# A change to a kernel

A Trainium2 kernel in raw Bass. Each change is traced through the code before it is run; then its result is given, and at the end why.

## The inputs

From the reference program:

~~~python
D_MODEL = 1024
BATCH = 1
SEQ = 256
DEPTH = 2
CHUNK = 64
N_MIXERS = 2
POOL_WINDOWS = (2, 4, 8, 16)
N_POOL_GROUPS = len(POOL_WINDOWS)
POOL_GROUP_DIM = D_MODEL // N_POOL_GROUPS
HEAD_DIM = 64
N_HEADS = D_MODEL // HEAD_DIM
Q_BLOCK = 128
D_FF_DENSE = ((8 * D_MODEL // 3 + 127) // 128) * 128
N_EXPERTS = 8
TOP_K = 2
D_FF_EXPERT = 7 * D_MODEL // 2
RMS_EPS = 1e-6
N_POOL_LAYERS = (DEPTH + 1) // 2
N_ATTN_LAYERS = DEPTH // 2
N_DENSE_LAYERS = (DEPTH + 1) // 2
N_MOE_LAYERS = DEPTH // 2
NEG_INF = -1e30
kernel_name = "hybrid_pool_fox_moe_trunk"
_drawn_inputs = setup_inputs
def setup_inputs(seed: int = 0) -> dict:
    key = jax.random.key(seed)
    ks = jax.random.split(key, 16)
    D, H = D_MODEL, N_HEADS
    def nrm(k, shape, fan_in):
        return jax.random.normal(k, shape, jnp.float32) * (fan_in ** -0.5)
    x = jax.random.normal(ks[0], (BATCH, SEQ, D), jnp.float32)
    norm_g = 1.0 + 0.05 * jax.random.normal(ks[1], (DEPTH, 4, D), jnp.float32)
    pool_w = nrm(ks[2], (N_POOL_LAYERS, N_POOL_GROUPS, POOL_GROUP_DIM, POOL_GROUP_DIM), POOL_GROUP_DIM)
    pool_scale = 1.0 + 0.1 * jax.random.normal(ks[3], (N_POOL_LAYERS, D), jnp.float32)
    attn_w_in = nrm(ks[4], (N_ATTN_LAYERS, D, 3 * D + H), D)
    attn_b_f = 3.0 + 0.5 * jax.random.normal(ks[5], (N_ATTN_LAYERS, H), jnp.float32)
    attn_w_out = nrm(ks[6], (N_ATTN_LAYERS, D, D), D)
    ffn_w_gate = nrm(ks[7], (N_DENSE_LAYERS, D, D_FF_DENSE), D)
    ffn_w_up = nrm(ks[8], (N_DENSE_LAYERS, D, D_FF_DENSE), D)
    ffn_w_down = nrm(ks[9], (N_DENSE_LAYERS, D_FF_DENSE, D), D_FF_DENSE)
    moe_w_router = nrm(ks[10], (N_MOE_LAYERS, D, N_EXPERTS), D)
    moe_w_gate = nrm(ks[11], (N_MOE_LAYERS, N_EXPERTS, D, D_FF_EXPERT), D)
    moe_w_up = nrm(ks[12], (N_MOE_LAYERS, N_EXPERTS, D, D_FF_EXPERT), D)
    moe_w_down = nrm(ks[13], (N_MOE_LAYERS, N_EXPERTS, D_FF_EXPERT, D), D_FF_EXPERT)
    return {"x": x, "norm_g": norm_g, "pool_w": pool_w, "pool_scale": pool_scale,
            "attn_w_in": attn_w_in, "attn_b_f": attn_b_f, "attn_w_out": attn_w_out,
            "ffn_w_gate": ffn_w_gate, "ffn_w_up": ffn_w_up, "ffn_w_down": ffn_w_down,
            "moe_w_router": moe_w_router, "moe_w_gate": moe_w_gate,
            "moe_w_up": moe_w_up, "moe_w_down": moe_w_down}
def setup_inputs(seed=0):
    import zlib
    import numpy as np
    out = dict(_drawn_inputs(seed))
    spreads = {}
    factors = {}
    for name, (base, spread) in spreads.items():
        noise = np.random.default_rng([zlib.crc32(name.encode()), seed]).standard_normal(out[name].shape)
        drawn = base * np.exp(spread * noise) if base else spread * noise
        out[name] = __import__('jax').numpy.asarray(drawn.astype(out[name].dtype))
    for name, factor in factors.items():
        out[name] = (out[name] * factor).astype(out[name].dtype)
    return out
~~~

## The kernel

This version passes the check below. Parts that the changes do not touch are left out, as marked.

~~~python
from contextlib import ExitStack
import numpy as np
import concourse.bass as bass
from concourse import mybir
P = 128
D = 1024
KB = D // P
T = 256
TB = T // P
HALF = 512
POOL_WINDOWS = (2, 4, 8, 16)
POOL_G = len(POOL_WINDOWS)
H = 16
HD = D // H
LO_ROW = 64
F_DENSE = 2816
FG = 256
N_FG = F_DENSE // FG
E = 8
F_EXP = 3584
N_EG = F_EXP // HALF
EPS = 1e-6
NEG_INF = -1e30
UNIT = 2048
RAW_SLOTS = 7
EXTRA_SLOTS = 4
SPLIT_SLOTS = 3
FFN_U0 = 1
V_U0 = FFN_U0 + 3 * N_FG
QK_U0 = V_U0 + 4
OUT_U0 = QK_U0 + H // 2
MOE_U0 = OUT_U0 + 4
ROUND_UNITS = 6 * N_EG
PAIRS = E // 2
X_PAIRS = 4
CAP = 128
CAP_B = 64
N_BG = 4
ELEMENTWISE = N_EG + N_BG
EXPERT_RING = [*range(11), *range(10), *range(11), *range(9), 10]
assert len(EXPERT_RING) == ROUND_UNITS
SELECT_STEPS = 10
C_IDENT = 0
C_ONES = 128
C_TRIS = 256
C_MASK = 384
C_IOTA = 768
C_ALL = 896
WARM_START = 24
WARM = (32, 30, 10, 12, 28, 4)
# ... lines 51 to 75 left out
def trunk(nc, x_d, norm_g, pool_w, pool_scale, w_in, b_f, w_out, ffn_gate, ffn_up, ffn_down,
# ... lines 77 to 81 left out
    ALU = mybir.AluOpType
    ACT = mybir.ActivationFunctionType
    AX = mybir.AxisListType
    with ExitStack() as ctx:
        def sb(name, shape, dt=f32):
            return ctx.enter_context(nc.sbuf_tensor(name, shape, dt))
        def sem(name):
            return ctx.enter_context(nc.semaphore(name))
# ... lines 90 to 96 left out
        with nc.sbuf_tensor("o_hi", [P, KB, T], f32r) as o_hi:
            pass
        y = sb("y", [P, TB, D])
        with nc.sbuf_tensor("gain", [P, 2, D], f32) as gain:
# ... lines 101 to 112 left out
        with nc.sbuf_tensor("small_w", [P, KB, H + E], f32) as small_w:
# ... lines 114 to 120 left out
        with nc.sbuf_tensor("bands", [P, POOL_G, 3 * P], f32) as bands, \
                nc.sbuf_tensor("scale", [P, D], f32) as scale:
            pass
        with ExitStack() as attn:
            def sa(name, shape, dt=f32):
                return attn.enter_context(nc.sbuf_tensor(name, shape, dt))
            qk = sa("qk", [P, 2 * T])
            logit = sa("logit", [P, 2, 3 * P])
            pT = sa("pT", [P, 2, 3 * P])
# ... lines 130 to 165 left out
        bank = [ctx.enter_context(nc.psum_tensor(f"bank{i}", [P, HALF], f32)) for i in range(8)]
# ... lines 167 to 170 left out
        lo_ready = sem("lo_ready")
        unit_used = sem("unit_used")
        b_used = sem("b_used")
        h_b_done = sem("h_b_done")
# ... lines 175 to 206 left out
        v_done = sem("v_done")
        q_done = sem("q_done")
        k_done = sem("k_done")
        s_psum = sem("s_psum")
        mx_done = sem("mx_done")
# ... lines 212 to 240 left out
        for u in range(MOE_U0):
            on_slot[u % RAW_SLOTS] += 32 if QK_U0 <= u < OUT_U0 else 16
            landed.append(on_slot[u % RAW_SLOTS])
        def moe_slot(j):
            place = EXPERT_RING[j % ROUND_UNITS]
            return (MOE_U0 + place) % RAW_SLOTS if place < RAW_SLOTS else place
        def moe_landed(p, j):
            s, places = moe_slot(j), [moe_slot(i) for i in range(ROUND_UNITS)]
            here = 16 * places.count(s)
            before = on_slot[s] if s < RAW_SLOTS else 0
            upto = places[:j % ROUND_UNITS + 1].count(s)
            return p * (2 * here) + (before + here * (j // ROUND_UNITS) + 16 * upto)
        def moe_last(j):
            return max(i for i in range(j - ROUND_UNITS, j) if moe_slot(i) == moe_slot(j))
        def raw_slot(s):
            return raw[:, s, :] if s < RAW_SLOTS else raw_extra[:, s - RAW_SLOTS, :]
        landed += [moe_landed(0, j) for j in range(SPLIT_SLOTS)]
        def u_gate(g):
            return FFN_U0 + (0 if g == 0 else 3 * g - 1 + 0)
        def u_up(g):
            return u_gate(g) + 1
        def u_down(g):
            return FFN_U0 + (3 * g + 4 if g < N_FG - 1 else 3 * g + 2)
        def j_gate(g):
            return 0 if g == 0 else 6 * g - 2
        def j_up(g):
            return j_gate(g) + 2
        def j_down(g):
            return 6 * g + 8 if g < N_EG - 1 else 6 * g + 4
        def b_cols(s):
            return D if s < N_BG - 1 else HALF
        def j_gate_b(s):
            return ROUND_UNITS + (0, 8, 20, 32)[s]
        def j_up_b(s):
            return ROUND_UNITS + (4, 12, 24, 34)[s]
        def j_down_b(s):
            return ROUND_UNITS + (16, 28, 36, 40)[s]
        def units_b(s):
            return 4 if s < N_BG - 1 else 2
        def used_b(p, j):
            return p * (2 * ROUND_UNITS) + 2 * (j - ROUND_UNITS + 1)
        def sq_at(n, tb):
            if n == 0:
                return tb + 1
            if n == 7:
                return 20 + 2 * tb + 2
            before, pre = 2 + 6 * ((n - 1) // 2), n % 2 == 0
            if n in (3, 4):
                return before + (4 + tb + 1 if pre else 2 * tb + 2)
            return before + 3 * tb + (3 if pre else 2)
        def slot_of(u):
            return u % RAW_SLOTS if u < MOE_U0 else moe_slot(u - MOE_U0)
        def blocks_of(slot, n):
            return slot.rearrange("p (b n) -> p b n", n=n)
        def part(t, s, n):
            return blocks_of(t[:, s, :], n)
        def input_part(t, phase, b):
            if phase == 0:
                return t[:, 2 * b:2 * b + 2, :]
            return t[:, 4 * (b % 2):4 * (b % 2) + 4, (b // 2) * P:(b // 2 + 1) * P]
        def bank_blocks(phase, b):
            return bank[b][:, :].rearrange("p (b n) -> p b n", n=T if phase == 0 else P)
        block = ctx.enter_context(nc.Block())
        @block.sync
        def _(sp):
            def rows(w, first, blocks, col, n):
                return w[first * P:(first + blocks) * P, col:col + n].rearrange("(b p) n -> p b n", p=P)
            def load(u, src, n):
                if u >= RAW_SLOTS:
                    sp.wait_ge(lo_ready, u - RAW_SLOTS + 1)
                sp.dma_start(part(raw, u % RAW_SLOTS, n), src).then_inc(raw_in[u % RAW_SLOTS], 16)
# ... lines 312 to 336 left out
            for j in range(H // 2):
                u = QK_U0 + j
                sp.wait_ge(lo_ready, u - RAW_SLOTS + 1)
                for i in range(2):
# ... lines 341 to 344 left out
            def matrix(w, e):
                return w[0, bass.ds(e, 1), :, :].rearrange("a k n -> (a k) n")
            def raw_free(p, j):
                pair, at = divmod(j, 2 * ROUND_UNITS)
                if at < ROUND_UNITS:
                    sp.wait_ge(lo_ready, p * ROUND_UNITS + (pair * ROUND_UNITS + MOE_U0 + at + 1))
                else:
                    sp.wait_ge(b_used, p * (2 * ROUND_UNITS) + (pair * 2 * ROUND_UNITS + used_b(0, at)))
            def load_e(p, j, src, n):
                s = moe_slot(j)
                if moe_last(j) >= 0:
                    raw_free(p, moe_last(j))
                elif EXPERT_RING[j] < RAW_SLOTS:
                    sp.wait_ge(lo_ready, MOE_U0 - RAW_SLOTS + EXPERT_RING[j] + 1)
                else:
                    sp.wait_ge(*[(unit_used, OUT_U0 + 1), (unit_used, MOE_U0), (x_done, 6),
                                 (x_done, 6)][EXPERT_RING[j] - RAW_SLOTS])
                sp.dma_start(blocks_of(raw_slot(s), n), src).then_inc(raw_in[s], 16)
# ... lines 363 to 375 left out
            def expert_b(p, e):
                gate_e, up_e, down_e = matrix(moe_gate, e), matrix(moe_up, e), matrix(moe_down, e)
                for s in range(-1, N_BG):
                    if s < N_BG - 1:
                        n, blocks = b_cols(s + 1), KB // units_b(s + 1)
                        for u in range(units_b(s + 1)):
                            load_e(p, j_gate_b(s + 1) + u, rows(gate_e, blocks * u, blocks, (s + 1) * D, n), n)
                        for u in range(units_b(s + 1)):
                            load_e(p, j_up_b(s + 1) + u, rows(up_e, blocks * u, blocks, (s + 1) * D, n), n)
                    if s >= 0:
                        for u in range(units_b(s)):
                            load_e(p, j_down_b(s) + u, rows(down_e, KB * s + 2 * u, 2, 0, D), D)
            def of_table(at):
                return sp.value_load(rtab_i[0:1, bass.ds(at, 1)], min_val=0, max_val=E - 1)
# ... lines 390 to 396 left out
            for tb in range(TB):
                for half in range(2):
                    cols = slice(half * HALF, (half + 1) * HALF)
                    sp.wait_ge(x_done, 2 * 3 + 2 * tb + half + 1)
                    sp.dma_start(out_d[0, tb * P:(tb + 1) * P, cols], x[:, tb, cols]).then_inc(out_in, 16)
            sp.wait_ge(out_in, 16 * 2 * TB)
        @block.scalar
        def _(sc):
            def split_hi(slot, source, arrived, used):
                sc.wait_ge(raw_in[source], arrived)
                if used is not None:
                    sc.wait_ge(unit_used, used)
                nc.scalar.activation(w_hi[:, slot, :], raw_slot(source), ACT.Copy).then_inc(hi_ready, 1)
            def hi(u):
                split_hi(u % SPLIT_SLOTS, slot_of(u), landed[u],
                         u - SPLIT_SLOTS + 1 if u >= SPLIT_SLOTS else None)
            def squares(n, tb):
                if n:
                    sc.wait_ge(x_done, n - 2 + tb + 1)
                nc.scalar.activation(xn[:, tb, :], x[:, tb, :], ACT.Square,
                                     accum_out=sums[:, n, tb, 0:1]).then_inc(sq_done, 1)
            def post_squares(n, tb, source, ready, squared, after=None):
                sc.wait_ge(*ready)
                for half in range(2):
                    if half == 1 and after is not None:
                        sc.wait_ge(yg_done, after)
                    nc.scalar.activation(squared(tb, half), source(tb, half), ACT.Square,
                                         accum_out=sums[:, n, tb, half:half + 1]).then_inc(sq_done, 1)
            def in_xn(tb, half):
                return xn[:, tb, half * HALF:(half + 1) * HALF]
            def in_v(tb, half):
                return v[:, tb, half * HALF:(half + 1) * HALF]
            def in_bank(tb, half):
                return bank[2 * tb + half][:, :]
            def in_y(tb, half):
                return y[:, tb, half * HALF:(half + 1) * HALF]
            def input_hi(phase, blocks=range(TB)):
                for b in [2 * tb + i for tb in blocks for i in range(2)]:
                    sc.wait_ge(tr_done, 4 * phase + b + 1)
                    nc.scalar.activation(input_part(h_hi, phase, b), bank_blocks(phase, b),
                                         ACT.Copy).then_inc(h_hi_done, 1)
# ... lines 438 to 453 left out
            def silu_group(q, used):
                sc.wait_ge(unit_used, used)
                if q is not None:
                    sc.wait_ge(act_done, q)
                nc.scalar.activation(silu[:, :], bank[0][:, :], ACT.Silu).then_inc(silu_done, 1)
            def aT_high(hi_count, q):
                sc.wait_ge(aT_psum, q)
                nc.scalar.activation(aT_hi[:, :], bank[2][:, :],
                                     ACT.Copy).then_inc(aT_hi_done, 1)
            hi(3)
            silu_group(None, u_gate(0) + 1)
            for g in range(N_FG):
                if g < N_FG - 1:
# ... lines 467 to 469 left out
                    if g > 0:
                        sc.wait_ge(unit_used, u_down(g - 1) + 1)
                    aT_high(g + 1, g + 1)
                    hi(u_down(g) + 1)
                else:
                    hi(V_U0)
                    sc.wait_ge(unit_used, u_down(g - 1) + 1)
                    aT_high(g + 1, g + 1)
                    hi(V_U0 + 1)
            def ffn_out(tb, half):
                return bank[4 + 2 * tb + half][:, :]
            post_squares(3, 0, ffn_out, (y0_psum, 2), in_xn, after=3)
            post_squares(3, 1, ffn_out, (unit_used, V_U0), in_xn)
            squares(4, 0)
            input_hi(2, [0])
# ... lines 485 to 487 left out
            hi(V_U0 + 3)
            hi(QK_U0)
            sc.wait_ge(fz_done, 1)
            nc.scalar.activation(fe[:, :], fe[:, :], ACT.Exp, scale=-1.0).then_inc(fe_done, 1)
            sc.wait_ge(fe_done, 1)
            nc.scalar.activation(fl[:, :], fe[:, :], ACT.Ln, bias=1.0).then_inc(fl_done, 1)
            for half in range(2):
                sc.wait_ge(unit_used, V_U0 + 2 * half + 2)
                for tb in range(TB):
                    nc.scalar.activation(v[:, tb, half * HALF:(half + 1) * HALF], bank[4 + 2 * half + tb][:, :],
                                         ACT.Copy).then_inc(v_done, 1)
                if half == 0:
                    hi(QK_U0 + 1)
            def pT_copy(j):
                for i in range(2):
                    sc.wait_ge(pT_psum, 2 * j + i + 1)
                    if j > 0:
                        sc.wait_ge(o_psum, j)
                    nc.scalar.activation(pT[:, i, :], bank[4 + i][:, 0:3 * P], ACT.Copy).then_inc(pT_done, 1)
            def out_hi(j):
                sc.wait_ge(o_psum, j + 1)
                nc.scalar.activation(o_hi[:, j, :], bank[6][:, 0:T], ACT.Copy).then_inc(o_hi_done, 1)
            for j in range(H // 2):
                hi(QK_U0 + j + 2)
                sc.wait_ge(unit_used, QK_U0 + j + 1)
                if j > 0:
                    sc.wait_ge(s_psum, 2 * j)
                nc.scalar.activation(qk[:, 0:T], bank[0][:, 0:T], ACT.Copy, scale=HD ** -0.5).then_inc(q_done, 1)
                if j > 0:
                    pT_copy(j - 1)
# ... lines 518 to 528 left out
            def attn_out(tb, half):
                return bank[(1, 2, 3, 7)[2 * tb + half]][:, :]
            post_squares(5, 0, attn_out, (y0_psum, 3), in_xn, after=7)
            squares(6, 0)
            post_squares(5, 1, attn_out, (unit_used, MOE_U0), in_xn, after=9)
            input_hi(3, [0])
            squares(6, 1)
# ... lines 536 to 540 left out
            def he_hi(p, ahead=0):
                for i in range(2):
                    sc.wait_ge(he_psum, p * 3 + (3 * ahead + i + 1))
                    nc.scalar.activation(h_hi[:, 4 * i:4 * i + 4, 0:P], bank_blocks(3, 6 + i),
                                         ACT.Copy).then_inc(he_hi_done, 1)
# ... lines 546 to 548 left out
            with sc.Fori(0, pairs) as p:
                def hi_e(j):
                    split_hi((MOE_U0 + j) % SPLIT_SLOTS, moe_slot(j),
                             moe_landed(p, j if j < ROUND_UNITS else j + ROUND_UNITS),
                             p * ROUND_UNITS + (MOE_U0 + j - SPLIT_SLOTS + 1))
                def used(j):
                    return p * ROUND_UNITS + (MOE_U0 + j + 1)
# ... lines 556 to 558 left out
                for g in range(N_EG):
                    if g < N_EG - 1:
# ... lines 561 to 566 left out
                        if g > 0:
                            sc.wait_ge(unit_used, used(j_down(g - 1) + 1))
                        aT_high(p * N_EG + (N_FG + g + 1), q0 + (g + 1))
                        hi_e(j_down(g))
                        hi_e(j_down(g) + 1)
                    else:
                        hi_e(j_down(g))
                        hi_e(j_down(g) + 1)
                        sc.wait_ge(unit_used, used(j_down(g - 1) + 1))
                        aT_high(p * N_EG + (N_FG + g + 1), q0 + (g + 1))
                sc.wait_ge(he_psum, p * 3 + 3)
                nc.scalar.activation(h_b[:, :, :], bank[6][:, :].rearrange("p (k c) -> p k c", c=CAP_B),
                                     ACT.Copy).then_inc(h_b_done, 1)
                sc.wait_ge(unit_used, used(ROUND_UNITS - 1))
                nc.scalar.activation(ye[:, 0:HALF], bank[4][:, :], ACT.Copy).then_inc(ye_act, 1)
                for s in range(N_BG):
# ... lines 583 to 601 left out
        def _(ve):
            steps = [0]
            def link(ins):
                steps[0] += 1
                ins.then_inc(dve, 1)
                ve.wait_ge(dve, steps[0])
            def split_lo(slot, source, ready):
                ve.wait_ge(hi_ready, ready)
                nc.vector.tensor_tensor(w_lo[:, slot, :], raw_slot(source), w_hi[:, slot, :].bitcast(f32),
                                        ALU.subtract).then_inc(lo_ready, 1)
            def lo(u):
                split_lo(u % SPLIT_SLOTS, slot_of(u), u + 1)
# ... lines 614 to 635 left out
            def gain_landed(n):
                if n < 2:
                    ve.wait_ge(gain_first[n], 16)
                else:
                    ve.wait_ge(gain_in[n % 2], 16 * (n // 2))
            def norm_x(n, tb):
                gain_landed(n)
                nc.vector.scalar_tensor_tensor(xn[:, tb, :], x[:, tb, :], rstd[:, n, tb:tb + 1],
                                               gain[:, n % 2, :], ALU.mult, ALU.mult).then_inc(xn_done, 1)
            def add_normed(n, tb, scaled):
                nc.vector.scalar_tensor_tensor(x[:, tb, :], scaled[:, tb, :], rstd[:, n, tb:tb + 1], x[:, tb, :],
                                               ALU.mult, ALU.add).then_inc(x_done, 1)
            def scale_bank(n, tb, to, source, ready, beside):
# ... lines 649 to 653 left out
                for half in (1, 0):
                    cols = slice(half * HALF, (half + 1) * HALF)
                    if beside and half == 0:
                        ve.wait_ge(sq_done, sq_at(n, tb) - 1)
                    nc.vector.tensor_tensor(to[:, tb, cols], source(tb, half), gain[:, n % 2, cols],
                                            ALU.mult).then_inc(yg_done, 1)
                yg[0] += 2
            def scaled_ready():
                ve.wait_ge(yg_done, yg[0])
            yg = [0]
            def input_lo(phase, blocks=range(TB)):
                for b in [2 * tb + i for tb in blocks for i in range(2)]:
                    ve.wait_ge(h_hi_done, 4 * phase + b + 1)
                    nc.vector.tensor_tensor(input_part(h_lo, phase, b), bank_blocks(phase, b),
                                            input_part(h_hi, phase, b).bitcast(f32),
                                            ALU.subtract).then_inc(h_lo_done, 1)
# ... lines 670 to 676 left out
            def pooled(tb):
                ve.wait_ge(*((y0_psum, 1), (unit_used, 1))[tb])
                for half in range(2):
                    cols = slice(half * HALF, (half + 1) * HALF)
                    nc.vector.tensor_tensor(y[:, tb, cols], bank[4 + 2 * tb + half][:, :], scale[:, cols],
                                            ALU.mult).then_inc(y_done, 1)
            def pooled_gain(tb):
                ve.wait_ge(y_done, 2 * tb + 2)
                nc.vector.tensor_tensor(xn[:, tb, :], y[:, tb, :], gain[:, 1, :], ALU.mult).then_inc(yg_done, 1)
                yg[0] += 1
# ... lines 687 to 702 left out
            lo(2)
            root(2, 1)
            norm_x(2, 1)
            input_lo(1, [1])
            for i, (wide, at, n) in enumerate(((wf2, 0, H), (wr2, H, E))):
                ve.wait_ge(small_hi, i + 1)
                nc.vector.tensor_tensor(wide[:, :, n:2 * n], small_w[:, :, at:at + n], wide[:, :, 0:n].bitcast(f32),
                                        ALU.subtract).then_inc(small_lo, 1)
            def gated(q, used):
                ve.wait_ge(silu_done, q)
                ve.wait_ge(unit_used, used)
                ve.wait_ge(aT_psum, q - 1) if not isinstance(q, int) or q > 1 else None
                nc.vector.tensor_tensor(act[:, :], silu[:, :], bank[1][:, :], ALU.mult).then_inc(act_done, 1)
            def aT_low(q):
                ve.wait_ge(aT_hi_done, q)
                nc.vector.tensor_tensor(aT_lo[:, :], bank[2][:, :], aT_hi[:, :].bitcast(f32),
                                        ALU.subtract).then_inc(aT_lo_done, 1)
            lo(3)
            gated(1, u_up(0) + 1)
            for g in range(N_FG):
                if g < N_FG - 1:
                    lo(u_up(g + 1))
                    lo(u_down(g))
                    aT_low(g + 1)
                    lo(u_down(g) + 1)
                    gated(g + 2, u_up(g + 1) + 1)
                else:
                    lo(V_U0)
                    aT_low(g + 1)
                    lo(V_U0 + 1)
            def ffn_out(tb, half):
                return bank[4 + 2 * tb + half][:, :]
            scale_bank(3, 0, y, ffn_out, (y0_psum, 2), True)
            root(3, 0)
            scaled_ready()
            add_normed(3, 0, y)
            scale_bank(3, 1, y, ffn_out, None, False)
            root(4, 0)
            norm_x(4, 0)
            root(3, 1)
            input_lo(2, [0])
            scaled_ready()
            add_normed(3, 1, y)
            root(4, 1)
            norm_x(4, 1)
            input_lo(2, [1])
            lo(V_U0 + 2)
            lo(V_U0 + 3)
            ve.wait_ge(small_in, 48)
            ve.wait_ge(f_psum, 1)
            link(nc.vector.tensor_scalar(fz[:, :], bank[2][0:H, 0:T], bf[:, 0:1], None, ALU.add))
            nc.vector.scalar_tensor_tensor(fe[:, :], fz[:, :], -1.0, fz[:, :], ALU.mult, ALU.max).then_inc(fz_done, 1)
            link(nc.vector.tensor_scalar(fz[:, :], fz[:, :], -1.0, 0.0, ALU.mult, ALU.max))
            lo(QK_U0)
            ve.wait_ge(fl_done, 1)
            link(nc.vector.tensor_tensor(fz[:, :], fz[:, :], fl[:, :], ALU.add))
            nc.vector.tensor_tensor_scan(ncT[:, :], fz[:, :], fz[:, :], 0.0, ALU.add, ALU.bypass).then_inc(dve, 1)
            steps[0] += 1
            nc.vector.memset(ncT2[:, :].bitcast(f32), 0.0).then_inc(dve, 1)
            steps[0] += 1
            ve.wait_ge(dve, steps[0])
            link(nc.vector.tensor_copy(ncT2[0:H, :], ncT[:, :]))
            nc.vector.tensor_tensor(ncT2[LO_ROW:LO_ROW + H, :], ncT[:, :], ncT2[0:H, :].bitcast(f32),
                                    ALU.subtract).then_inc(ncT_done, 1)
            lo(QK_U0 + 1)
            def out_lo(j):
                ve.wait_ge(o_hi_done, j + 1)
                nc.vector.tensor_tensor(o_lo[:, j, :], bank[6][:, 0:T], o_hi[:, j, :].bitcast(f32),
                                        ALU.subtract).then_inc(o_lo_done, 1)
            for j in range(H // 2):
                ve.wait_ge(q_done, j + 1)
                if j > 0:
                    ve.wait_ge(s_psum, 2 * j)
                nc.vector.tensor_copy(qk[:, T:2 * T], bank[0][:, T:2 * T]).then_inc(k_done, 1)
                lo(QK_U0 + j + 2)
                for i in range(2):
                    ve.wait_ge(s_psum, 2 * j + i + 1)
                    if j > 0:
                        ve.wait_ge(pT_psum, 2 * (j - 1) + i + 1)
                    for b in range(TB):
                        step = nc.vector.tensor_tensor_reduce(
                            out=logit[:, i, b * P:(2 * b + 1) * P], in0=bank[1 + i][:, b * P:(2 * b + 1) * P],
                            in1=consts[:, C_MASK + b * P:C_MASK + (2 * b + 1) * P], scale=1.0, scalar=NEG_INF,
                            op0=ALU.add, op1=ALU.max, accum_out=mx[:, j, 2 * i + b:2 * i + b + 1])
                    link(step)
                    nc.vector.tensor_scalar(nmx[:, j, 2 * i:2 * i + 2], mx[:, j, 2 * i:2 * i + 2], -1.0, None,
                                            ALU.mult).then_inc(mx_done, 1)
                if j > 0:
                    out_lo(j - 1)
                for i in range(2):
                    ve.wait_ge(exp_done, 4 * j + 2 * i + 2)
                    link(nc.vector.reciprocal(rden[:, j, 2 * i:2 * i + 2], den[:, j, 2 * i:2 * i + 2]))
                    for b in range(TB):
                        lt = logit[:, i, b * P:(2 * b + 1) * P]
                        step = nc.vector.tensor_scalar(lt, lt, rden[:, j, 2 * i + b:2 * i + b + 1], None, ALU.mult)
                    step.then_inc(p_done, 1)
            out_lo(H // 2 - 1)
            for i in range(2):
                lo(OUT_U0 + 2 + i)
            def attn_out(tb, half):
                return bank[(1, 2, 3, 7)[2 * tb + half]][:, :]
            scale_bank(5, 0, v, attn_out, (y0_psum, 3), True)
            root(5, 0)
            scaled_ready()
            add_normed(5, 0, v)
            root(6, 0)
            norm_x(6, 0)
            scale_bank(5, 1, v, attn_out, (unit_used, MOE_U0), True)
            root(5, 1)
            scaled_ready()
            add_normed(5, 1, v)
            input_lo(3, [0])
            root(6, 1)
            norm_x(6, 1)
            input_lo(3, [1])
            for j in range(2):
                lo(MOE_U0 + j)
            iota = consts[:, C_IOTA:C_IOTA + P]
            iota8 = consts[:, C_IOTA:C_IOTA + E]
            tie, key, place, small, base, cap, big, incl, more, shift, first = (ctab[:, i, :] for i in range(11))
            nc.vector.tensor_scalar(tie, iota8, -1.0, float(E), ALU.mult, ALU.add)
            link(nc.vector.tensor_scalar(first, iota8, 0.0, float(2 * T * E), ALU.is_equal, ALU.mult))
            link(nc.vector.tensor_tensor(tie, tie, first, ALU.add))
            link(nc.vector.tensor_scalar(iota_b[:, :], iota, float(CAP_B), float(-CAP_B), ALU.is_ge, ALU.mult))
            link(nc.vector.tensor_tensor(iota_b[:, :], iota_b[:, :], iota, ALU.add))
            ve.wait_ge(lgT_psum, 1)
            nc.vector.tensor_copy(lgT, bank[4][0:E, 0:T]).then_inc(lgT_done, 1)
            ve.wait_ge(lg_psum, 1)
            link(nc.vector.tensor_copy(lg[:, :, :], bank[5][:, 0:TB * E].rearrange("p (b e) -> p b e", e=E)))
            for tb in range(TB):
                step = nc.vector.max(top[:, tb, :], lg[:, tb, :])
            link(step)
            for tb in range(TB):
                step = nc.vector.max_index(topi[:, tb, :], top[:, tb, :], lg[:, tb, :])
            link(step)
            link(nc.vector.tensor_copy(topf[:, :, :], topi[:, :, 0:2]))
            nc.vector.tensor_tensor(gtmp[:, :, 0:1], top[:, :, 1:2], top[:, :, 0:1], ALU.subtract).then_inc(gap_done, 1)
            for tb in range(TB):
                for i in range(2):
                    step = nc.vector.tensor_scalar(m12[:, tb, i, :], iota8, topf[:, tb, i:i + 1], None, ALU.is_equal)
            link(step)
            nc.vector.tensor_tensor(mboth[:, :, :], m12[:, :, 0, :], m12[:, :, 1, :], ALU.add).then_inc(m_done, 1)
            ve.wait_ge(gexp_done, 1)
            link(nc.vector.tensor_scalar(gtmp[:, :, 2:3], gtmp[:, :, 1:2], 1.0, None, ALU.add))
# ... lines 847 to 910 left out
            def he_lo(p, ahead=0):
                for i in range(2):
                    ve.wait_ge(he_hi_done, p * 2 + (2 * ahead + i + 1))
                    nc.vector.tensor_tensor(h_lo[:, 4 * i:4 * i + 4, 0:P], bank_blocks(3, 6 + i),
                                            h_hi[:, 4 * i:4 * i + 4, 0:P].bitcast(f32),
                                            ALU.subtract).then_inc(he_lo_done, 1)
# ... lines 917 to 920 left out
            with ve.Fori(0, pairs) as p:
                def lo_e(j):
                    split_lo((MOE_U0 + j) % SPLIT_SLOTS, moe_slot(j), p * ROUND_UNITS + (MOE_U0 + j + 1))
                def used(j):
                    return p * ROUND_UNITS + (MOE_U0 + j + 1)
                def accumulate(scattered):
                    for tb in range(TB):
                        for half in range(2):
                            cols = slice(half * HALF, (half + 1) * HALF)
                            ve.wait_ge(sc_psum, scattered + (2 * tb + half + 1))
                            nc.vector.tensor_tensor(y[:, tb, cols], y[:, tb, cols], bank[4 + 2 * tb + half][:, :],
                                                    ALU.add).then_inc(acc_done, 1)
                q0 = p * ELEMENTWISE + N_FG
# ... lines 934 to 936 left out
                for g in range(N_EG):
# ... lines 938 to 947 left out
                    else:
                        lo_e(j_down(g))
                        lo_e(j_down(g) + 1)
                        aT_low(p * N_EG + (N_FG + g + 1))
                ve.wait_ge(unit_used, used(ROUND_UNITS - 1))
                nc.vector.tensor_copy(ye[:, HALF:D], bank[5][:, :]).then_inc(ye_dve, 1)
                ve.wait_ge(acc_done, p * 8 + 2)
# ... lines 955 to 980 left out
            for tb in range(TB):
                for half in range(2):
                    cols = slice(half * HALF, (half + 1) * HALF)
                    nc.vector.scalar_tensor_tensor(x[:, tb, cols], xn[:, tb, cols], rstd[:, 7, tb:tb + 1],
                                                   x[:, tb, cols], ALU.mult, ALU.add).then_inc(x_done, 1)
        @block.tensor
        def _(pe):
            mm = nc.tensor.matmul
            def three(out, a_hi, a_lo, b_hi, b_lo, first, last):
                mm(out, a_hi, b_hi, start=first, stop=False)
                mm(out, a_hi, b_lo, start=False, stop=False)
                return mm(out, a_lo, b_hi, start=False, stop=last)
            def keep_warm(n, source=ident, to=bank[0]):
                for _ in range(n):
                    mm(to[:, 0:P], source, source, start=True, stop=True)
            def weights(u, n):
                s = u % SPLIT_SLOTS
                pe.wait_ge(lo_ready, u + 1)
                return part(w_hi, s, n), part(w_lo, s, n)
            def input_transposed(phase, tb):
                pe.wait_ge(xn_done, 2 * phase + tb + 1)
                for i in range(2):
                    for k in range(4):
                        c = (4 * i + k) * P
                        step = nc.tensor.transpose(bank[2 * tb + i][:, k * P:(k + 1) * P], xn[:, tb, c:c + P],
                                                   ident)
                    step.then_inc(tr_done, 1)
            def three_t(to, wide, n):
                for k in range(KB):
                    step = three(to, wide[:, k, 0:n], wide[:, k, n:2 * n], h_hi[:, k, :], h_lo[:, k, :],
                                 k == 0, k == KB - 1)
                return step
# ... lines 1013 to 1016 left out
            def pool_first(k):
                mm(bank[k // 2][:, (k % 2) * T:(k % 2 + 1) * T], xn[:, 0, k * P:(k + 1) * P], bands[:, k // 2, 0:T],
                   start=True, stop=False)
            def pool_second(k):
                return mm(bank[k // 2][:, (k % 2) * T + P:(k % 2 + 1) * T], xn[:, 1, k * P:(k + 1) * P],
                          bands[:, k // 2, T:T + P], start=False, stop=True)
# ... lines 1023 to 1030 left out
            for tb in range(TB):
                tok = slice(tb * P, (tb + 1) * P)
                for g in range(POOL_G):
# ... lines 1034 to 1036 left out
                    for i in range(2):
                        k = 2 * g + i
                        step = three(to, h_hi[:, k, tok], h_lo[:, k, tok], hi[:, k, :], lo[:, k, :], i == 0, i == 1)
                step.then_inc((y0_psum, unit_used)[tb], 1)
            pe.wait_ge(consts_in, 16)
            keep_warm(WARM[0])
            def ffn_in(u, to, blocks=range(TB)):
                hi, lo = weights(u, FG)
                for tb in blocks:
                    tok = slice(tb * P, (tb + 1) * P)
                    for k in range(KB):
                        step = three(to[:, tb * FG:(tb + 1) * FG], h_hi[:, k, tok], h_lo[:, k, tok],
                                     hi[:, k, :], lo[:, k, :], k == 0, k == KB - 1)
                if TB - 1 in blocks:
                    step.then_inc(unit_used, 1)
            def transpose_act(q, sources):
                pe.wait_ge(act_done, q)
                pe.wait_ge(aT_lo_done, q - 1) if not isinstance(q, int) or q > 1 else None
                for i, source in enumerate(sources):
                    step = nc.tensor.transpose(bank[2][:, i * P:(i + 1) * P], source, ident)
                step.then_inc(aT_psum, 1)
# ... lines 1058 to 1060 left out
                ffn_in(u_gate(0), bank[0], [tb])
                ffn_in(u_up(0), bank[1], [tb])
            pe.wait_ge(x_done, 2)
            for g in range(N_FG):
                if g < N_FG - 1:
                    pe.wait_ge(silu_done, g + 1)
                    ffn_in(u_gate(g + 1), bank[0])
                transpose_act(g + 1, [act[:, tb * FG + f * P:tb * FG + (f + 1) * P] for f in range(2) for tb in range(TB)])
                if g < N_FG - 1:
                    ffn_in(u_up(g + 1), bank[1])
                pe.wait_ge(aT_lo_done, g + 1)
                hi, lo = weights(u_down(g), D)
                for tb in range(TB):
                    for half in range(2):
                        cols = slice(half * HALF, (half + 1) * HALF)
                        for f in range(2):
                            tok = slice(f * T + tb * P, f * T + (tb + 1) * P)
                            step = three(bank[4 + 2 * tb + half][:, :], aT_hi[:, tok], aT_lo[:, tok],
                                         hi[:, f, cols], lo[:, f, cols], g == 0 and f == 0, g == N_FG - 1 and f == 1)
                    if g == N_FG - 1 and tb == 0:
                        step.then_inc(y0_psum, 1)
                step.then_inc(unit_used, 1)
            def v_unit(i, blocks=range(TB)):
                hi, lo = weights(V_U0 + i, HALF)
                for tb in blocks:
                    tok = slice(tb * P, (tb + 1) * P)
                    for k in range(4):
                        kb = 4 * (i % 2) + k
                        step = three(bank[4 + 2 * (i // 2) + tb][:, :], h_hi[:, kb, tok], h_lo[:, kb, tok],
                                     hi[:, k, :], lo[:, k, :], kb == 0, kb == KB - 1)
                if TB - 1 in blocks:
                    step.then_inc(unit_used, 1)
            keep_warm(WARM[1])
            for tb in range(TB):
                input_transposed(2, tb)
                pe.wait_ge(h_lo_done, 2 * 4 + 2 * tb + 2)
                v_unit(0, [tb])
                v_unit(1, [tb])
            pe.wait_ge(small_lo, 2)
            three_t(bank[2][0:H, 0:T], wf2, H).then_inc(f_psum, 1)
            v_unit(2)
            v_unit(3)
            def heads_transposed(j):
                for i in range(2):
                    pe.wait_ge(p_done, 2 * j + i + 1)
                    if j > 0:
                        pe.wait_ge(pT_done, 2 * (j - 1) + i + 1)
                    for c in range(3):
                        step = nc.tensor.transpose(bank[4 + i][:, c * P:(c + 1) * P], logit[:, i, c * P:(c + 1) * P],
                                                   ident)
                    step.then_inc(pT_psum, 1)
            def head_outputs(j):
                if j > 0:
                    pe.wait_ge(o_lo_done, j)
                for i in range(2):
                    pe.wait_ge(pT_done, 2 * j + i + 1)
                    c = (2 * j + i) * HD
                    to = bank[6][i * HD:(i + 1) * HD, :]
                    mm(to[:, 0:T], v[:, 0, c:c + HD], pT[:, i, 0:T], start=True, stop=False)
                    step = mm(to[:, P:T], v[:, 1, c:c + HD], pT[:, i, T:3 * P], start=False, stop=True)
                step.then_inc(o_psum, 1)
            for j in range(H // 2):
                hi, lo = weights(QK_U0 + j, T)
                if j == 0:
                    pe.wait_ge(v_done, 4)
                    pe.wait_ge(heads_in, 16)
                    pe.wait_ge(ncT_done, 1)
                for i in range(2):
                    for k in range(KB):
                        cols = slice(i * P, (i + 1) * P)
                        step = three(bank[0][:, i * T:(i + 1) * T], hi[:, k, cols], lo[:, k, cols],
                                     h_hi[:, k, :], h_lo[:, k, :], k == 0, k == KB - 1)
                step.then_inc(unit_used, 1)
                if j > 0:
                    heads_transposed(j - 1)
                pe.wait_ge(q_done, j + 1)
                pe.wait_ge(k_done, j + 1)
                if j > 0:
                    pe.wait_ge(mx_done, 2 * (j - 1) + 2)
                def logits(i, b):
                    return bank[1 + i][:, b * P:b * P + (b + 1) * P]
                for b in range(TB):
                    for i in range(2):
                        h0 = i * HD
                        mm(logits(i, b), qk[h0:h0 + HD, b * P:(b + 1) * P], qk[h0:h0 + HD, T:T + (b + 1) * P],
                           start=True, stop=False)
                    for i in range(2):
                        step = mm(logits(i, b), head_row[:, 2 * j + i, :], ncT2[:, 0:(b + 1) * P], start=False,
                                  stop=True)
                        if b == TB - 1:
                            step.then_inc(s_psum, 1)
                if j > 0:
                    head_outputs(j - 1)
            heads_transposed(H // 2 - 1)
            head_outputs(H // 2 - 1)
            pe.wait_ge(o_lo_done, H // 2)
            pe.wait_ge(mx_done, H)
            for w, tb in ((0, 0), (0, 1), (1, 0), (2, 0), (3, 0), (1, 1), (2, 1), (3, 1)):
                hi, lo = weights(OUT_U0 + w, D)
                tok = slice(tb * P, (tb + 1) * P)
                for half in range(2):
                    cols = slice(half * HALF, (half + 1) * HALF)
                    for i in range(2):
                        k = 2 * w + i
                        step = three(bank[(1, 2, 3, 7)[2 * tb + half]][:, :], o_hi[:, k, tok], o_lo[:, k, tok],
                                     hi[:, i, cols], lo[:, i, cols], k == 0, k == KB - 1)
                if w == 3 and tb == 0:
                    step.then_inc(y0_psum, 1)
                if tb == 1:
                    step.then_inc(unit_used, 1)
            keep_warm(WARM[2])
            input_transposed(3, 0)
            keep_warm(WARM[4], to=bank[5])
            input_transposed(3, 1)
            pe.wait_ge(h_lo_done, 4 * 4)
            three_t(bank[4][0:E, 0:T], wr2, E).then_inc(lgT_psum, 1)
            pe.wait_ge(lgT_done, 1)
            for tb in range(TB):
                step = nc.tensor.transpose(bank[5][:, tb * E:(tb + 1) * E], lgT[:, tb * P:(tb + 1) * P], ident[0:E, 0:E])
            step.then_inc(lg_psum, 1)
            keep_warm(WARM[5])
            pe.wait_ge(m_done, 1)
            ones, before = consts[:, C_ONES:C_ONES + P], consts[:, C_TRIS:C_TRIS + P]
            mm(bank[5][:, 0:E], before, mboth[:, 0, :], start=True, stop=True)
            mm(bank[5][:, E:2 * E], ones, mboth[:, 0, :], start=True, stop=False)
            mm(bank[5][:, E:2 * E], before, mboth[:, 1, :], start=False, stop=True)
            mm(bank[5][:, 2 * E:3 * E], ones, mboth[:, 0, :], start=True, stop=False)
            mm(bank[5][:, 2 * E:3 * E], ones, mboth[:, 1, :], start=False, stop=True).then_inc(rank_psum, 1)
            def gather(ready, slots):
                pe.wait_ge(sel_ready, ready)
                for k in range(KB):
                    at = (k % (HALF // slots)) * slots
                    for tb in range(TB):
                        step = mm(bank[6 + k * slots // HALF][:, at:at + slots], xn[:, tb, k * P:(k + 1) * P],
                                  sel[:, tb, 0:slots], start=(tb == 0), stop=(tb == 1))
                    if at + slots == HALF:
                        step.then_inc(he_psum, 1)
            keep_warm(WARM[3])
            gather(2, CAP)
            pe.wait_ge(rtab_done, 1)
            pairs = pe.value_load(rtab_i[0:1, 0:1], min_val=PAIRS, max_val=PAIRS + X_PAIRS)
            def weights_e(p, j, n):
                s = (MOE_U0 + j) % SPLIT_SLOTS
                pe.wait_ge(lo_ready, p * ROUND_UNITS + (MOE_U0 + j + 1))
                return part(w_hi, s, n), part(w_lo, s, n)
            def expert_in(p, j, to, tokens=None):
                for i in range(2):
                    if tokens is not None:
                        pe.wait_ge(he_lo_done, tokens + i)
                    hi, lo = weights_e(p, j + i, HALF)
                    for k in range(4):
                        kb = 4 * i + k
                        step = three(to[:, :], h_hi[:, kb, 0:P], h_lo[:, kb, 0:P], hi[:, k, :], lo[:, k, :],
                                     kb == 0, kb == KB - 1)
                    step.then_inc(unit_used, 1)
            pe.wait_ge(silu_done, N_FG)
            expert_in(0, j_gate(0), bank[0], 1)
            with pe.Fori(0, pairs) as p:
                q0 = p * ELEMENTWISE + N_FG
                def raw_b(j, n):
                    pe.wait_ge(raw_in[moe_slot(j)], moe_landed(p, j))
                    return blocks_of(raw_slot(moe_slot(j)), n)
                def in_b(j, s, to):
                    units, n = units_b(s), b_cols(s) // 2
                    for u in range(units):
                        w = raw_b(j + u, 2 * n)
                        for i in range(KB // units):
                            k = u * (KB // units) + i
                            for t in range(2):
                                step = mm(to[t * CAP_B:(t + 1) * CAP_B, 0:n], h_b[:, k, :], w[:, i, t * n:(t + 1) * n],
                                          start=(k == 0), stop=(k == KB - 1))
                                if i == KB // units - 1:
                                    step.then_inc(b_used, 1)
# ... lines 1234 to 1246 left out
                def gates_transposed(rounds):
                    pe.wait_ge(sel_done, rounds)
                    for tb in range(TB):
                        step = nc.tensor.transpose(bank[3][:, tb * P:(tb + 1) * P], gsel[:, tb, :], ident)
                    step.then_inc(gT_psum, 1)
# ... lines 1252 to 1254 left out
                for g in range(N_EG):
# ... lines 1256 to 1267 left out
                    for i in range(2):
                        hi, lo = weights_e(p, j_down(g) + i, D)
                        for half in range(2):
                            cols = slice(half * HALF, (half + 1) * HALF)
                            for f in range(2):
                                blk = slice((2 * i + f) * P, (2 * i + f + 1) * P)
                                step = three(bank[4 + half][:, :], aT_hi[:, blk], aT_lo[:, blk], hi[:, f, cols],
                                             lo[:, f, cols], g == 0 and i == 0 and f == 0,
                                             g == N_EG - 1 and i == 1 and f == 1)
                        step.then_inc(unit_used, 1)
                pe.wait_ge(silu_done, q0 + N_EG)
                pe.wait_ge(h_b_done, p + 1)
# ... lines 1280 to 1321 left out
        def _(po):
            free = {2: (xn_done, 2), 3: (x_done, 2), 4: (xn_done, 4), 5: (x_done, 4), 6: (xn_done, 6), 7: (x_done, 6)}
            for n in range(2, 8):
# ... lines 1325 to 1327 left out
                if n == 2:
                    po.wait_ge(y_done, 4)
                    po.dma_start(head_row[:, :, :], heads_d.bitcast(f32r)).then_inc(heads_in, 16)
            po.wait_ge(unit_used, MOE_U0)
            for tb in range(TB):
                nc.gpsimd.memset(y[:, tb, :], 0.0).then_inc(acc_done, 1)
# ... lines 1334 to 1348 left out
_INS = ["x", "norm_g", "pool_w", "pool_scale", "attn_w_in", "attn_b_f", "attn_w_out", "ffn_w_gate", "ffn_w_up",
# ... lines 1350 to 1371 left out
def kernel(**inputs):
    import concourse.bacc as bacc
    from concourse.bass_utils import run_bass_kernel_spmd
    nc = bacc.Bacc("TRN2", target_bir_lowering=False, num_devices=1)
    arrays, args = {}, []
    for name, a in [(n, np.ascontiguousarray(inputs[n])) for n in _INS] + list(_constants().items()):
        arrays[f"in_{name}"] = a
        args.append(nc.dram_tensor(f"in_{name}", a.shape, mybir.dt.from_np(a.dtype), kind="ExternalInput").ap())
    args.append(nc.dram_tensor("out_x", (1, T, D), mybir.dt.float32, kind="ExternalOutput").ap())
    trunk(nc, *args)
    result = run_bass_kernel_spmd(nc, [arrays], core_ids=[0])
    return result.results[0]["out_x"]
~~~

## The check

Each version is built for the chip and then run in the instruction-level simulator with its race detector on. The run must end, and the outputs must be finite and agree with the reference within bounds. A version can fail by a data race, a semaphore race, a deadlock, NaN or inf, wrong values, a read of memory that it has not written, or a refusal by the build. The simulator fills memory that was never written with NaN and refuses most reads of bytes that still belong to an earlier tile.

## Change 1, to the kernel above

~~~diff
--- before.py
+++ after.py
@@ -770,7 +770,7 @@
                 nc.vector.tensor_tensor(o_lo[:, j, :], bank[6][:, 0:T], o_hi[:, j, :].bitcast(f32),
                                         ALU.subtract).then_inc(o_lo_done, 1)
             for j in range(H // 2):
-                ve.wait_ge(q_done, j + 1)
+                ve.wait_ge(unit_used, QK_U0 + j + 1)
                 if j > 0:
                     ve.wait_ge(s_psum, 2 * j)
                 nc.vector.tensor_copy(qk[:, T:2 * T], bank[0][:, T:2 * T]).then_inc(k_done, 1)
~~~

### Trace

1. The single hunk: in the vector block's head loop, the wait before `tensor_copy(qk[:, T:2 * T], bank[0][:, T:2 * T])` changes from `q_done >= j + 1` to `unit_used >= QK_U0 + j + 1`. It touches bank 0, the k half of `qk`, and the semaphores `q_done` (now no longer waited on by the vector engine here), `unit_used`, and `k_done`.

2. Who increments `q_done`? Scalar: `nc.scalar.activation(qk[:, 0:T], bank[0][:, 0:T], ACT.Copy, scale=HD ** -0.5).then_inc(q_done, 1)`, after `sc.wait_ge(unit_used, QK_U0 + j + 1)` and, for j > 0, `sc.wait_ge(s_psum, 2 * j)`. The old vector wait therefore placed the k copy after the q copy's completion. The new wait is the same one scalar uses, so both copies become ready on the same event.

3. Is the data for k ready under the new wait? PE computes both halves, i = 0 into `bank[0][:, 0:T]` and i = 1 into `bank[0][:, T:2T]`, then `step.then_inc(unit_used, 1)` on the last matmul. The Trainium skill's tensor-engine page states that matmuls complete in program order, so the count covers both halves. Values: V_U0 = 1 + 33 = 34, QK_U0 = 38; head pair 0 waits for 39, pair 3 for 42, pair 7 for 46. Each unit increments once: pool 1, 33 FFN units to 34, V four to 38, pair 0 makes 39. The read-after-write on bank 0 closes.

4. Is the write to `qk[:, T:2T]` free? The previous readers are the logits matmuls of j - 1, closed by `ve.wait_ge(s_psum, 2 * j)`. `s_psum` gets two increments per j, the last on the final b for i = 1, so count 2j covers all logits of j - 1. For j = 0 there is no earlier reader of `qk`. That line still stands.

5. Do the two copies now meet in one PSUM bank? Scalar reads columns 0..255 and vector reads columns 256..511 of `bank[0]`. The bank is `[P, HALF]` fp32, 512 × 4 = 2048 bytes, exactly one bank, and both reads span partitions 0..127, all four quadrants. The PSUM page of the Trainium skill says that ScalarE and VectorE reading one bank × quadrant at once raise `PSUM_COLLISION`, reads against reads at disjoint columns included. So disjoint columns do not help.

6. Does another wait separate them? For j = 0, scalar runs `hi(QK_U0 + 2)`, then waits for 39 and copies. Vector, after `lo(QK_U0 + 1)`, waits for 39 and copies, with `lo(QK_U0 + 2)` only afterwards. `hi(40)` waits for `unit_used >= 38`, before unit 39 ends, so scalar is likely parked at the same wait. For j = 3, scalar waits for 42 and `s_psum >= 6`; vector the same two. Neither engine waits on `q_done` or `k_done` of the other. Both start when PE's last increment lands, or when the later of the two does.

7. Could an earlier vector wait imply that q is done? At j the vector's prior work was for j - 1, with `exp_done` of j - 1, a scalar increment preceding scalar's q copy of j. That gives no order on the q copy. In the other direction, scalar's q copy of j needs no `k_done`. The pair is unordered for each j from 0 to 7, and both reads take a sizeable time: 256 columns each.

8. Does PE still have all its guards? It waits `q_done >= j + 1` and `k_done >= j + 1` before the logits, and the next `bank[0]` write, for j + 1, follows those waits in program order. PE overwriting bank 0 before either copy is thus excluded. Removing the vector's q wait strands nothing: counts of `q_done` are unchanged and PE still meets them.

9. Could the cycle of waits deadlock? Vector now waits on less: `unit_used` 39 + j depends on `lo_ready` for that unit, issued one trip or more earlier (`lo(QK_U0 + 1)` before the loop, `lo(QK_U0 + j + 2)` inside). Scalar had already required it for q. No new dependency arises. The values copied also remain right if the reads are undisturbed.

10. Weighing: the data dependencies of k, the slot reuse of `qk` and the PE guards all close. What remains open is the scalar read and the vector read of bank 0, same quadrants, both released by one increment and ordered by nothing. The check counts a PSUM bank conflict as a data race, and the race detector is on; the opportunity recurs for every j and the timing makes overlap nearly certain at j = 0. The forecast is a failure by bank conflict on `bank[0]`, with doubt only as to whether the detector flags two reads.

Verdict before the run: it fails with a data race (chance of passing: 14 in 100).

### Result

The version failed with a data race.

~~~text
PsumBankConflict: PSUM bank conflict (core 0): Activation READ(bank0) and the earlier DVE READ(bank0) both use PSUM bank 0, partitions 0-31, and nothing orders them: the earlier instruction is DVE instruction #200 and engine Activation is only synchronized with DVE instructions through #198.
Prior Instruction I-2142 : DVE TensorCopy wait:S[unit_used]>=39 out=[dt.float32@qk_set+256:[[512, 128], [1, 256]]] in=[dt.float32@bank0_set+256:[[512, 128], [1, 256]]]  update:S[k_done]++1
Current Instruction I-1106 : ACT Activation wait:S[unit_used]>=39 out=[dt.float32@qk_set:[[512, 128], [1, 256]]] in=[dt.float32@bank0_set:[[512, 128], [1, 256]], 0, 0.125, 0] func=ActivationFunctionType.Copy  update:S[q_done]++1
~~~

## Trying a fix

Steps 5 to 7 already found it: the scalar q copy and the vector k copy (DVE #200), both released by `unit_used` at 39, read `bank0` unordered. Activation knows DVE only through #198, so a repair that leaves both reads in `bank0` must order the pair. A `k_done` wait before the q copy keeps the changed line.

~~~diff
--- before.py
+++ after.py
@@ -513,4 +513,5 @@
                 if j > 0:
                     sc.wait_ge(s_psum, 2 * j)
+                sc.wait_ge(k_done, j + 1)
                 nc.scalar.activation(qk[:, 0:T], bank[0][:, 0:T], ACT.Copy, scale=HD ** -0.5).then_inc(q_done, 1)
                 if j > 0:
~~~

The k copy of trip j gives `k_done` its increment j + 1, so the q copy now follows it on bank 0. The new risk is a deadlock. The vector's k copy no longer needs `q_done`, and its work of trip j - 1 already had to finish before `pT_copy(j - 1)`, the scalar's next step after the q copy, so its scalar inputs come earlier. `k_done` rises in order on one engine. A second fault looks unlikely. Chance of passing: 94 in 100.

The patched version passed the check.

The run confirms that waiting for `k_done` before the q copy orders the two bank 0 reads, without deadlock; the patched version was not run on a chip. It cures the fault and keeps the change's line, but gives up any overlap of the two copies. The forecast's "no longer needs `q_done`" holds for the same trip: for j > 0, `s_psum >= 2 * j` rests on the previous trip's `q_done`.

## Why change 1 failed

The Trainium skill's PSUM page and the message give the rule: two engines on one bank and quadrant need an order, even for reads. Before the change, the vector's wait on `q_done` placed its read after the scalar read had completed.

A chip could return wrong data if the two reads overlap in time: the page reports an error status and mostly wrong data for colliding readers. This kernel's overlap there is not run.

The trace in hindsight. The forecast was right. Steps 5 and 7 decided it and hold: both reads lie in one bank over all four quadrants, and no wait orders either copy after the other. Recounted: QK_U0 = 34 + 4 = 38, so the first wait is 39; for j = 3 it is 42 with `s_psum >= 6`. Step 10's doubt whether the detector flags two reads is settled: it does. Step 3's single increment for the pool comes from `step.then_inc((y0_psum, unit_used)[tb], 1)`, which is printed. Step 6's "Both start when PE's last increment lands, or when the later of the two does" says too much: the counts only permit each copy, and an engine still busy with earlier work, such as the vector's scaling for trip j - 1, starts later. Step 6's "likely parked" and step 10's "nearly certain" overlap are estimates of timing; the message needs only the missing order, which the patched version supplies.

To carry over. When a wait on another engine's completion is replaced by a wait on the common producer, check whether the two consumers use the same PSUM bank and quadrants: reads of disjoint columns by ScalarE and VectorE still need an order.
